# A change to a kernel

A Trainium2 kernel in raw Bass. Each change is traced through the code before it is run; then its result is given, and at the end why.

## The inputs

From the reference program:

~~~python
D_MODEL = 1024
BATCH = 1
SEQ = 512
DEPTH = 1
N_MEM = 256
SC_WIDTH = D_MODEL
SC_KERNEL = 3
CF_WIDTH = D_MODEL
CF_KERNEL = 31
XA_HEADS = 4
XA_HEAD_DIM = D_MODEL // XA_HEADS
PEER_HEADS = 8
PEER_NKEYS = 128
PEER_TOPK = 16
PEER_QDIM = 256
PEER_HALF = PEER_QDIM // 2
PEER_EXPERTS = PEER_NKEYS * PEER_NKEYS
PEER_CHUNK = 128
IN_COLS = 3 * SC_WIDTH + 2 * CF_WIDTH + 2 * D_MODEL
EPS = 1e-6
N_META = 16
D_FF = 2816
RET_HEADS = 4
RET_DK = 256
RET_DV = 512
RET_CHUNK = 128
ATT_HEADS = 8
ATT_DH = 128
IDX_HEADS = 8
IDX_DH = 64
TOPK_MAX = 256
DSA_QBLOCK = 32
ROPE_THETA = 10000.0
RET_QK = RET_HEADS * RET_DK
RET_V = RET_HEADS * RET_DV
ATT_W = ATT_HEADS * ATT_DH
IDX_Q = IDX_HEADS * IDX_DH
IN_SPLITS = (RET_QK, RET_QK, RET_V, RET_V, ATT_W, ATT_W, ATT_W, IDX_Q, IDX_DH, IDX_HEADS, D_MODEL, D_MODEL)
D_IN = sum(IN_SPLITS)
_drawn_inputs = setup_inputs
def setup_inputs(seed=0):
    out = dict(first_inputs(seed))
    for name, value in second_inputs(seed + 1).items():
        if name != "x":
            out[name + "_2"] = value
    return out
def setup_inputs(seed=0):
    import zlib
    import numpy as np
    out = dict(_drawn_inputs(seed))
    spreads = {}
    factors = {'cf_b_pw1': 3.134,
     'cf_ln_g': 2.995,
     'cf_ln_b': 3.303,
     'norm_xa_g': 5.986,
     'norm_mem_g': 5.062,
     'ffn1_norm_2': 5.226,
     'mix_norm_2': 3.769,
     'ffn2_norm_2': 7.048,
     'final_norm_2': 2.876}
    for name, (base, spread) in spreads.items():
        noise = np.random.default_rng([zlib.crc32(name.encode()), seed]).standard_normal(out[name].shape)
        drawn = base * np.exp(spread * noise) if base else spread * noise
        out[name] = __import__('jax').numpy.asarray(drawn.astype(out[name].dtype))
    for name, factor in factors.items():
        out[name] = (out[name] * factor).astype(out[name].dtype)
    return out
~~~

## The kernel

This version passes the check below. Parts that the changes do not touch are left out, as marked.

~~~python
from contextlib import ExitStack, contextmanager
from dataclasses import dataclass
import numpy as np
import concourse.bass as bass
from concourse import mybir
F32 = mybir.dt.float32
F32R = mybir.dt.float32r
BF16 = mybir.dt.bfloat16
U32 = mybir.dt.uint32
ACT = mybir.ActivationFunctionType
ALU = mybir.AluOpType
AX = mybir.AxisListType.X
P = 128
D = 1024
KT = D // P
S = 512
QT = S // P
META = 16
# ... lines 19 to 23 left out
XA_HEADS, XA_DT = 4, 2
XA_SCALE = 256 ** -0.5
PEER_HEADS, TOPK = 8, 16
# ... lines 27 to 29 left out
FT = FF // P
RET_HEADS, RET_DK, RET_DV = 4, 256, 512
# ... lines 32 to 37 left out
READY = 4
LOW = 6
SPLIT_BY_DVE = 6 * KT + READY + 3
# ... lines 41 to 58 left out
class Counter:
# ... lines 60 to 68 left out
    def value(self, shift=0):
        now = self.base + self.k + shift
        return now if self.i is None else self.i * self.per + now
# ... lines 72 to 75 left out
    def take(self):
        now = self.base + self.k
        self.k += 1
        slot, before = now % self.n, now // self.n
        if self.i is not None:
            assert self.per % self.n == 0
            before = self.i * (self.per // self.n) + before
        return self.first + slot, before
# ... lines 84 to 86 left out
class Chain(Counter):
    def __init__(self, eng, sem):
        super().__init__()
        self.eng, self.sem = eng, sem
    def step(self, ins):
        ins.then_inc(self.sem, 1)
        self.k += 1
    def wait(self, back=0):
        self.eng.wait_ge(self.sem, self.value(-back))
# ... lines 96 to 104 left out
HALF = S // 2
# ... lines 106 to 126 left out
FIRST = 128
QUERIES, OUTS = 6 * KT + 4 * KT + 8, 6 * KT + 4 * KT + 24
AGAIN = [*range(QUERIES, QUERIES + 8), *range(OUTS, FIRST)]
BLOCK1 = FIRST + len(AGAIN)
BLOCK2 = 4 * FT + 2 * 3 * KT + 5 + 12 * RET_HEADS + 6 * KT + 3 * ATT_HEADS
# ... lines 132 to 137 stand in the diff
def woven_by(t):
    if t < 0:
        return 0
# ... lines 141 to 173 left out
def choices_by(n):
    last = STEPS[-1] + STEP_LAG
    if n <= last:
        return (n + 1) * CHOICES // (last + 1)
    return min(3 * CHOICES, CHOICES + (n - last) * 2 * CHOICES // (PURE - 12 - last))
GATE_PICK = {next(n for n in range(PURE) if choices_by(n) >= (tt - 1) * CHOICES + GATE_STEP): tt
             for tt in range(1, QT)}
def columns(T):
    return [(c, min(P, T - c)) for c in range(0, T, P)]
def turned_columns(T):
    whole = [(P, 0, T // P)]
    return whole + [(T % P, T // P, T // P + 1)] if T % P else whole
class Banks:
    def __init__(self, uses, *banks):
        self.uses, self.banks, self.n = uses, banks, 0
    def take(self):
        b = self.banks[self.n % len(self.banks)]
        self.n += 1
        self.uses[b] += 1
        return b, self.uses[b] - 1
# ... lines 194 to 203 left out
    for c, _ in counters:
# ... lines 205 to 207 left out
def build(nc, slabs_d, xT_d, memT_d, metaT_d, vecs_d, consts_d, consts16_d, subk_d, wi_d, peer_uv_d, out_d,
          n_slabs):
    ctx = ExitStack()
    with ctx:
        def sb(name, shape, dt=F32):
            return ctx.enter_context(nc.sbuf_tensor(name, shape, dt))
        def sem(name):
            return ctx.enter_context(nc.semaphore(name))
        slab_h = sb("slabs_rounded", [P, READY, D], F32R)
        low_at = nc.sbuf_base
        raw = sb("raw_slabs", [P, LOW, D])
        slab_l = nc.alloc_sbuf_tensor_at("slabs_remainder", [P, LOW, D], F32R, offset=low_at).ap()
        xT = sb("xT", [P, KT, T2])
# ... lines 221 to 247 left out
        SQ = ARENA - KT * T2
        sq = Part(SQ)(KT, T2)
# ... lines 250 to 265 left out
        B2 = 2 * PEER_HEADS
# ... lines 267 to 298 left out
        N = KT * HALF
        xop_both = tuple(pairs[:, :, j * N:(j + 1) * N].rearrange("p h (k n) -> p k h n", k=KT) for j in range(2))
        xop = [tuple(pairs[:, g, j * N:(j + 1) * N].rearrange("p (k n) -> p k n", k=KT) for j in range(2))
# ... lines 302 to 326 left out
        subs = [part(B2, P), sub_1, late_subs[:, 0], late_subs[:, 1]]
# ... lines 328 to 417 left out
        psum = ctx.enter_context(nc.psum_tensor("psum", [P, 8, 512], F32))
        slab_landed = [sem(f"slab_landed_{s}") for s in range(LOW)]
        slab_rounded = sem("slab_rounded")
        slab_ready = [sem(f"slab_ready_{s}") for s in range(READY)]
        rounded = sem("activation_rounded")
        split = sem("activation_split")
        slab_used = sem("slab_used")
        bank_full = [sem(f"bank_full_{b}") for b in range(8)]
        bank_free = [sem(f"bank_free_{b}") for b in range(8)]
# ... lines 427 to 450 left out
        norm_out = sem("norm_done")
        cf_centred = sem("conformer_centred")
        cf_silu = sem("conformer_silu")
        merged_done = sem("merged_done")
# ... lines 455 to 460 stand in the diff
        uv_landed = [sem(f"uv_landed_{j}") for j in range(SLOTS)]
        dotted = sem("dots_done")
        uv_used = [sem(f"uv_used_{j}") for j in range(SLOTS)]
# ... lines 464 to 487 left out
        FULL = ((0, S),)
# ... lines 489 to 495 left out
        def _(sp):
            for n in range(SLABS):
                if n == 0:
                    sp.wait_ge(x_loaded[KT // 2 - 1], 16)
                if n >= LOW:
                    sp.wait_ge(slab_used, n - LOW + 2)
                sp.dma_start(raw[:, n % LOW, :], slabs_d[SOURCE[n]])\
                    .then_inc(slab_landed[n % LOW], 16)
            sp.wait_ge(norm_out, KT * NORMS)
# ... lines 505 to 508 left out
        def _(pe):
# ... lines 510 to 519 left out
            class Slab:
                def __init__(self):
                    self.low = (slabs.base + slabs.k) % LOW
                    assert slabs.i is None or slabs.per % LOW == 0
                    self.slot, n = slabs.take()
                    pe.wait_ge(slab_ready[self.slot], n + 1)
                    self.told = False
                def add(self, out, tile, x, start, stop, values=False, width=P):
                    mine = slice(tile * width, (tile + 1) * width)
                    wh, wl = slab_h[:, self.slot, mine], slab_l[:, self.low, mine]
                    xh, xl = x
                    for j, (w, y) in enumerate(((wh, xh), (wh, xl), (wl, xh))):
                        a, b = (y, w) if values else (w, y)
                        m = pe.matmul(out, a, b, start=start and j == 0, stop=stop and j == 2)
                        if not self.told:
# ... lines 535 to 540 stand in the diff
                splits[0] += n
                pe.wait_ge(split, splits[0])
            def coming(n=KT):
                splits[0] += n
                return splits[0] - n
            def product(rhs, parts=FULL, off=0, since=None):
                w = Slab()
                for a, n in parts:
                    b = claim(gm)
                    for k in range(KT):
                        if since is not None and a == 0:
                            pe.wait_ge(split, since + k + 1)
                        m = w.add(psum[:, b, 0:n], k, cols(rhs, k, off + a, off + a + n), k == 0, k == KT - 1)
                    m.then_inc(bank_full[b], 1)
            def grab(ring):
                b, n = ring.take()
                pe.wait_ge(bank_free[b], n + 1)
                return b, n
            def emptied(bn):
                pe.wait_ge(bank_free[bn[0]], bn[1] + 2)
            def half_product(x, since=None, per=1):
                bn = grab(gm)
                w = Slab()
                for k in range(KT):
# ... lines 565 to 570 stand in the diff
                sums[0] += 1
                pe.wait_ge(tiles_summed, sums[0])
                for a, n in parts:
                    b = claim(at)
                    pe.matmul(psum[:, b, 0:n], ones[:, :], norm_rs[:, a:a + n], start=True, stop=True)\
                        .then_inc(bank_full[b], 1)
            def mean_squares(T):
                sums[0] += 1
                pe.wait_ge(tiles_summed, sums[0])
                b = claim(at)
                for j, (c, n) in enumerate(columns(T)):
                    m = pe.matmul(psum[0:n, b, j:j + 1], norm_rs[:, c:c + n], ones[:, 0:1], start=True, stop=True)
                m.then_inc(bank_full[b], 1)
            def spread(T):
                spreads[0] += 1
                pe.wait_ge(norm_recip, spreads[0])
                b = claim(at)
                for j, (c, n) in enumerate(columns(T)):
                    m = pe.matmul(psum[:, b, c:c + n], turned_recip[0:n, j:j + 1].to_broadcast([n, P]),
                                  ident[0:n, 0:n], start=True, stop=True)
                m.then_inc(bank_full[b], 1)
            def norm(T=S):
                mean_squares(T)
                spread(T)
                return coming()
            for b in range(8):
                pe.sem_inc(bank_free[b], 1)
            pe.wait_ge(loaded, 16 * 2)
            since = norm()
            with repeat(pe, 2, [(slabs, 24), (gm, 24)]):
                for c in range(4):
                    for j in range(6):
                        product(op, since=None if c or j else since)
# ... lines 604 to 609 left out
            mean_squares(S)
            since = coming()
            for i in range(4):
                for c in range(2):
                    product(op)
                    if i == c == 0:
                        spread(S)
                for c in range(2):
                    product(cfs, since=None if i or c else since)
            since = coming()
            for m in range(KT):
                product(op, since=None if m else since)
                if m == 1:
                    mean_squares(MEM)
                if m == 2:
                    spread(MEM)
            of_memory = coming()
            key_banks, query_banks, value_banks, turned_banks, sub_banks = {}, {}, {}, {}, {}
# ... lines 628 to 634 stand in the diff
                    w = Slab()
                    for j in range(KT // 2):
                        k = s * KT // 2 + j
                        for t, (b, _) in enumerate(banks):
                            m = w.add(psum[:, b, 0:256], j, cols(memN, k, t * P, (t + 1) * P), k == 0, k == KT - 1,
                                      True, 256)
                            if k == KT - 1:
                                m.then_inc(bank_full[b], 1)
            def head_scores(g, n):
                for d in range(XA_DT):
                    emptied(key_banks[n, d])
                    emptied(query_banks[n, d])
                b = claim(at)
                for j in range(2):
                    for d in range(XA_DT):
                        m = pe.matmul(psum[:, b, j * MEM:(j + 1) * MEM],
                                      xq[g][:, n, d * HALF + j * P:d * HALF + (j + 1) * P],
                                      xk[:, n, d * MEM:(d + 1) * MEM], start=d == 0, stop=d == XA_DT - 1)
                m.then_inc(bank_full[b], 1)
            def head_turned(g, n):
                pe.wait_ge(xa_probs, XA_HEADS * g + n + 1)
                b, _ = turned_banks[n] = grab(at)
# ... lines 657 to 660 left out
                m.then_inc(bank_full[b], 1)
            def head_sums(g, n):
# ... lines 663 to 666 left out
                for e in range(XA_DT):
# ... lines 668 to 670 left out
                m.then_inc(bank_full[b], 1)
            def subscores(g, j):
                emptied(sub_banks[j])
                b = claim(at)
                for t in range(2):
                    m = pe.matmul(psum[:, b, t * P:(t + 1) * P], pq[g][:, j % 4, t * P:(t + 1) * P],
# ... lines 677 to 683 stand in the diff
                for q in range(2):
                    b = claim(at)
                    for k in range(4):
                        m = pe.transpose(psum[:, b, k * P:(k + 1) * P], normed[:, 4 * q + k, t * P:(t + 1) * P],
                                         ident[:, :])
                    m.then_inc(bank_full[b], 1)
            head_key(0, 0)
            mean_squares(S)
            head_key(0, 1)
            spread(S)
            of_stream = coming()
            for n in range(1, XA_HEADS):
                for d in range(XA_DT):
                    head_key(n, d)
            for n in range(XA_HEADS):
                for d in range(XA_DT):
# ... lines 700 to 715 left out
            since = coming(XA_HEADS)
            out = Slab()
            b = claim(gm)
            for k in range(KT):
                if k == 6:
                    head_sums(0, 3)
                if k % 2 == 0:
                    pe.wait_ge(split, since + k // 2 + 1)
                m = out.add(psum[:, b, 0:HALF], k, cols(xop[0], k, 0, HALF), k == 0, k == KT - 1)
# ... lines 725 to 731 stand in the diff
            subscores(0, B2 - 1)
            assert slabs.value() == FIRST
            stream_rows(sq, 0)
            stream_rows(sq, 1)
            for n in range(XA_HEADS):
                for d in range(XA_DT):
                    head_query(1, n, d)
            def second_half():
# ... lines 740 to 762 left out
                since = coming(XA_HEADS)
# ... lines 764 to 773 left out
                since = coming()
# ... lines 775 to 790 left out
            def weigh(n):
# ... lines 792 to 796 left out
                for q in range(2):
# ... lines 798 to 802 left out
                    if p == PICKS - 1:
                        m.then_inc(bank_full[b], 1)
                if p < PICKS - 1:
                    m.then_inc(uv_used[slot], 1)
            def turn_rows(sums, turned):
                for q in range(2):
# ... lines 809 to 814 left out
                    m.then_inc(bank_full[b], 1)
# ... lines 816 to 839 left out
            def one(x, off, n, bank, col=0, since=None, per=1, tell=True):
                w = slab()
                for k in range(KT):
                    if since is not None and k % per == 0:
                        pe.wait_ge(split, since + k // per + 1)
                    m = w.add(psum[:, bank, col:col + n], k, cols(x, k, off, off + n), k == 0, k == KT - 1)
                if tell:
                    m.then_inc(bank_full[bank], 1)
# ... lines 848 to 853 left out
            def rows_of(x, off, meta, before=None):
                banks = [grab(gm), grab(gm)]
                m_bank = grab(at) if meta else None
                for s in range(KT // 2):
# ... lines 858 to 860 left out
                    for j in range(2):
                        k = 2 * s + j
                        how = (k == 0, k == KT - 1, True, S)
                        if meta:
                            m = w.add(psum[:, m_bank[0], :], j, cols(x, k, 0, P), *how)
                            if k == KT - 1:
                                m.then_inc(bank_full[m_bank[0]], 1)
                        for tt, (b, _) in enumerate(banks):
                            m = w.add(psum[:, b, :], j, cols(x, k, off + tt * P, off + (tt + 1) * P), *how)
                            if k == KT - 1:
                                m.then_inc(bank_full[b], 1)
                return banks + ([m_bank] if meta else [])
            def swiglu(x, hid, T):
                since = norm(T)
# ... lines 875 to 877 left out
                since = coming(FT)
                for c in range(KT):
                    b = claim(gm)
                    for s, nk in enumerate((8, 8, 6)):
                        w = slab()
                        for k in range(nk):
                            f = 8 * s + k
                            if c == 0:
                                pe.wait_ge(split, since + f + 1)
                            m = w.add(psum[:, b, 0:T], k, cols(hid, f, 0, T), f == 0, f == FT - 1)
                    m.then_inc(bank_full[b], 1)
            def mixer(h, r):
                x, nq = r.op, len(h.judged) * P
                since = norm(h.T)
# ... lines 892 to 900 left out
                m.then_inc(bank_full[b], 1)
                def index_scores():
# ... lines 903 to 905 left out
                    for j, tt in enumerate(h.judged):
                        w = (h.first + tt + 1) * P
                        g = 2 if 2 * w <= 512 else 1
                        for head in range(0, IDX_HEADS, g):
# ... lines 910 to 916 left out
                            m.then_inc(bank_full[b], 1)
                            yield
                def head_sums(i):
# ... lines 920 to 923 left out
                    m.then_inc(bank_full[b], 1)
# ... lines 925 to 931 left out
                for i in range(RET_HEADS):
# ... lines 933 to 951 left out
                    for s in range(-1, len(keys)):
# ... lines 953 to 961 left out
                        if c or s == len(keys) - 1:
                            m.then_inc(bank_full[b], 1)
# ... lines 964 to 967 left out
                    for e in range(4):
# ... lines 969 to 976 left out
                        if e % 2:
                            m.then_inc(bank_full[b], 1)
# ... lines 979 to 982 left out
                since = coming(2 * RET_HEADS)
                for c in range(KT):
# ... lines 985 to 987 left out
                    for s in range(2):
                        w = slab()
                        for k in range(KT):
                            if c == 0 and k % 2 == 0:
                                pe.wait_ge(split, since + 4 * s + k // 2 + 1)
                            m = w.add(psum[:, b, col:col + HALF], k, cols(r.yr_s, 8 * s + k, 0, HALF), s + k == 0,
                                      s == 1 and k == KT - 1)
                    if c % 2:
                        m.then_inc(bank_full[b], 1)
# ... lines 997 to 1003 left out
                def head_scores(i):
                    pe.wait_ge(att_rope, 2 * (ATT_HEADS * h.n + i + 1))
                    own = r.ak[:, i % 2]
                    for pieces in score_pieces(h):
# ... lines 1008 to 1016 left out
                        m.then_inc(bank_full[b], 1)
# ... lines 1018 to 1020 left out
                for i in range(ATT_HEADS):
# ... lines 1022 to 1027 left out
                    for pieces in turned_pieces(h):
# ... lines 1029 to 1032 left out
                        m.then_inc(bank_full[turned[-1][0]], 1)
# ... lines 1034 to 1037 left out
                    m.then_inc(bank_full[turned[-1][0]], 1)
# ... lines 1039 to 1051 left out
                    m.then_inc(bank_full[b], 1)
                    if i + 2 == ATT_HEADS:
                        one(x, h.off, HALF, claim(gm))
                for y in (r.opn, r.opm):
                    since = coming(KT // 2)
# ... lines 1057 to 1068 left out
            totals.append((slabs.value(), *uses))
        @block.scalar
        def _(act):
# ... lines 1072 to 1078 left out
            def full(bn):
                act.wait_ge(bank_full[bn[0]], bn[1] + 1)
                return bn[0]
# ... lines 1082 to 1085 left out
            def round_(dst, src):
                act.activation(dst, src, ACT.Copy).then_inc(rounded, 1)
            ahead = Ahead()
            def split_ahead(n=1):
                for _ in range(n):
                    if ahead.i is None and ahead.base + ahead.k >= SLABS:
                        return
                    j, r = ahead.slot()
# ... lines 1094 to 1100 stand in the diff
                T = parts[-1][0] + parts[-1][1]
                for k in range(KT):
                    split_ahead(first[k] if first else 0)
                    if here and k % 2 == 0:
                        act.wait_ge(here[k // 2], 16)
                    for b, n in made[k] if made else ():
                        act.wait_ge(bank_free[b], n + 2)
                    if after_norm:
                        act.wait_ge(norm_out, KT * (norms[0] - 1) + k + 1)
                    act.activation(squares[:, k, 0:T], src[:, k, off:off + T], ACT.Square).then_inc(norm_sq, 1)
                    split_ahead(then[k] if then else 0)
                split_ahead(last)
                at.take(), at.take()
                turned_roots(T)
                if dst:
                    for k in range(KT):
                        if k in between:
                            between[k]()
                        act.wait_ge(norm_out, KT * (norms[0] - 1) + k + 1)
                        round_(tile_of(dst[0], k, T), as_tile_of(dst[0], sq[:, k, 0:T]))
                    splits[0] += KT
                    act.wait_ge(split, splits[0])
            for k in range(0, KT, 2):
                act.dma_start(xT[:, k:k + 2, META:T2], xT_d[:, k:k + 2, :]).then_inc(x_loaded[k // 2], 16)
            act.dma_start(vecs[:, :], vecs_d).then_inc(loaded, 16)
            act.dma_start(fixed[:, :], consts_d[:, 0:FIXED]).then_inc(loaded, 16)
            act.dma_start(xT[:, :, 0:META], metaT_d).then_inc(mem_loaded, 16)
            norm(xT, off=META, last=1, here=x_loaded, between={0: lambda: split_ahead(READY - 1)})
            with repeat(act, 2, [(gm, 24), (ahead, 24)]) as i:
                for c in range(4):
# ... lines 1131 to 1136 left out
                    act.activation(xs[:, c % 2, :], psum[:, b, :], ACT.Copy).then_inc(bank_free[b], 1)
# ... lines 1138 to 1151 left out
            for k in range(KT):
                if k in (0, 4):
                    split_ahead()
                act.wait_ge(norm_out, KT * (norms[0] - 1) + k + 1)
# ... lines 1156 to 1176 left out
            made = [[gm.take()] for _ in range(KT)]
# ... lines 1178 to 1180 left out
            def head_key(n, d):
                b = full(gm.take())
                act.activation(xk[:, n, d * MEM:(d + 1) * MEM], psum[:, b, 0:MEM], ACT.Copy).then_inc(bank_free[b], 1)
# ... lines 1184 to 1192 left out
            def head_exps(g, n, bn):
                b = bn[0]
                act.wait_ge(xa_bias, XA_HEADS * g + n + 1)
# ... lines 1196 to 1199 left out
                act.wait_ge(xa_exp, 2 * (XA_HEADS * g + n + 1))
                act.sem_inc(bank_free[b], 1)
            def head_turned(g, n):
                b = full(at.take())
                act.activation(xpt[g][:, n % 2, :], psum[:, b, :], ACT.Copy).then_inc(bank_free[b], 1)
# ... lines 1205 to 1210 left out
            norm(xT, off=META, dst=xop_both, made=made, then=(0,) * 4 + (1, 1, 1, 0),
# ... lines 1212 to 1214 left out
            for n in range(XA_HEADS):
                for d in range(XA_DT):
# ... lines 1217 to 1230 left out
            head_sums(0, 2)
            head_turned(0, 3)
            head_sums(0, 3)
# ... lines 1234 to 1240 stand in the diff
            def stream_rows(rows):
                for row_of in rows:
                    for q in range(2):
# ... lines 1244 to 1254 stand in the diff
                for d in range(XA_DT):
                    head_query(1, n, d)
            def second_half():
# ... lines 1258 to 1285 left out
                for k in range(KT + 1):
# ... lines 1287 to 1289 left out
                    if k:
                        act.wait_ge(bank_free[before[0]], before[1] + 2)
                        act.activation(squares_b[:, k - 1, :], xT[:, k - 1, META + HALF:T2], ACT.Square)                            .then_inc(norm_sq, 1)
# ... lines 1293 to 1302 left out
                for k in range(KT):
                    act.wait_ge(norm_out, KT * (norms[0] - 1) + k + 1)
# ... lines 1305 to 1343 left out
            def take_sums(tt, sums, turned):
                for q in range(2):
                    b = full(sums[q])
                    if q:
                        act.sem_inc(uv_used[(tt * PICKS + PICKS - 1) % SLOTS], 1)
                    if turned:
                        pb, pn = turned[q]
                        act.wait_ge(bank_full[pb], pn + 1)
# ... lines 1352 to 1390 left out
            def square(dst, k, x0, n):
                act.activation(dst[:, k, 0:n], xT[:, k, x0:x0 + n], ACT.Square).then_inc(norm_sq, 1)
# ... lines 1393 to 1395 left out
            def round_normed(dst, src, n):
                for k in range(KT):
                    act.wait_ge(norm_out, KT * (norms[0] - 1) + k + 1)
# ... lines 1399 to 1425 left out
            def load(dst, col, done):
                act.dma_start(dst, consts_d[:, col:col + dst.shape[1]]).then_inc(done, 16)
            def mixer(h, r):
# ... lines 1429 to 1455 left out
                for i in range(RET_HEADS):
# ... lines 1457 to 1480 left out
                    for tt in range(2):
                        b = full(banks[tt])
                        act.activation(r.rv[:, tt, :], psum[:, b, :], ACT.Copy).then_inc(bank_free[b], 1)
                    if h.off:
                        b = full(meta)
                        act.activation(r.rvm, psum[0:META, b, :], ACT.Copy).then_inc(bank_free[b], 1)
# ... lines 1487 to 1496 left out
                    for e in range(2):
# ... lines 1498 to 1500 left out
                        act.activation(r.ry[:, 2 * e:2 * e + 2, :], y, ACT.Copy).then_inc(bank_free[b], 1)
# ... lines 1502 to 1569 left out
                for i in range(ATT_HEADS):
# ... lines 1571 to 1584 left out
                    act.activation(r.aptm, psum[0:META, b, 0:HALF], ACT.Copy).then_inc(bank_free[b], 1)
# ... lines 1586 to 1589 left out
                    act.activation(r.oT[:, i, :], psum[:, b, 0:HALF], ACT.Copy).then_inc(bank_free[b], 1)
# ... lines 1591 to 1610 left out
            for h, r in zip(HALVES, rooms):
# ... lines 1612 to 1618 left out
                for k in range(KT):
                    act.wait_ge(norm_out, KT * (norms[0] - 1) + k + 1)
# ... lines 1621 to 1646 left out
                if h.n == 0:
                    act.wait_ge(norm_out, KT * norms[0])
# ... lines 1649 to 1652 left out
        def _(dve):
# ... lines 1654 to 1658 left out
            def sync_apart():
                sync()
                dve.sem_inc(dve_passed, 1)
            def full(bn):
                dve.wait_ge(bank_full[bn[0]], bn[1] + 1)
                return bn[0]
            def remainder(dst, src, high):
                splits.k += 1
                dve.wait_ge(rounded, splits.value())
                dve.tensor_tensor(dst, src, high.bitcast(F32), ALU.subtract).then_inc(split, 1)
# ... lines 1669 to 1680 left out
            def turned_mean(T):
# ... lines 1682 to 1686 left out
                dve.sem_inc(bank_free[b], 1)
                dve.sem_inc(norm_mean, 1)
            def turned_reciprocal(T):
# ... lines 1690 to 1694 left out
                dve.sem_inc(norm_recip, 1)
            def norm(src, dst, gain, parts=FULL, off=0, dst_off=0, pair=None, squares=sq,
                     between={}):
                T = parts[-1][0] + parts[-1][1]
                for k in range(squared[0], KT):
                    sum_square(k, T, squares)
                squared[0] = 0
                turned_mean(T)
                turned_reciprocal(T)
                by = full(at.take())
                def rest(k):
                    if pair:
                        remainder(tile_of(pair[1], k, T), as_tile_of(pair[1], dst[:, k, 0:T]), tile_of(pair[0], k, T))
                for k in range(KT):
                    if k in between:
                        between[k]()
                    dve.scalar_tensor_tensor(out=dst[:, k, dst_off:dst_off + T], in0=src[:, k, off:off + T],
                                             scalar=vec(gain, k), in1=psum[:, by, 0:T], op0=ALU.mult, op1=ALU.mult)\
                        .then_inc(norm_out, 1)
                    if k:
                        rest(k - 1)
                norms[0] += 1
                dve.wait_ge(norm_out, KT * norms[0])
                dve.sem_inc(bank_free[by], 1)
                rest(KT - 1)
            def add_to_stream(scale=1.0, parts=FULL, off=META, summing=True, squares=sq):
                T = parts[-1][0] + parts[-1][1]
                for k in range(KT):
                    for a, n in parts:
                        b = full(gm.take())
                        x = xT[:, k, off + a:off + a + n]
# ... lines 1726 to 1735 left out
            dve.sem_inc(merged_done, 1)
            step(dve.memset(cfp[:, :, 0:CF_K - 1], 0.0))
            step(dve.memset(scp[:, :, 0:SC_K - 1], 0.0))
            sync()
            norm(xT, sq, "norm_mix", off=META, pair=op, between={0: lambda: dve.wait_ge(loaded, 16 * 2)})
            def slab_remainder(q):
                j, r = q % READY, q % LOW
                dve.wait_ge(slab_rounded, q + 1)
                dve.tensor_tensor(slab_l[:, r, :], raw[:, r, :], slab_h[:, j, :].bitcast(F32), ALU.subtract)\
                    .then_inc(slab_ready[j], 1)
            for q in range(READY, 2 * READY):
                slab_remainder(q)
            def gated(k):
                b = full(gm.take())
                dve.tensor_tensor(merged[:, k, :], psum[:, b, :], merged[:, k, :], ALU.mult).then_inc(bank_free[b], 1)
            for c in range(KT):
# ... lines 1752 to 1769 left out
                dve.sem_inc(scy_made, 1)
# ... lines 1771 to 1860 left out
            def head_rest(n, g, bn):
                b = full(bn)
                two = slice(2 * n, 2 * n + 2)
                remainder(xop[g][1][:, two, :], psum[:, b, :].rearrange("p (e n) -> p e n", e=2), xop[g][0][:, two, :])
                dve.wait_ge(split, splits.value())
                dve.sem_inc(bank_free[b], 1)
            norm(xT, sq, "norm_xa", off=META, pair=xop_both)
            skip(gm, 2 * XA_HEADS * XA_DT)
# ... lines 1869 to 1883 left out
            skip(at, 1)
            head_values(3)
            head_rest(2, 0, at.take())
            skip(at, 1)
# ... lines 1888 to 1894 stand in the diff
                some, rows = slice(h0, h1), slice(2 * h0, 2 * h1)
                four = [P, h1 - h0, TOPK, TOPK]
                tk_in = subs[tt]
                for q in halves_here:
# ... lines 1899 to 1913 left out
                cand = subs[tt].rearrange("p (h a) n -> p h (a n)", h=PEER_HEADS)
# ... lines 1915 to 1940 left out
                if h1 == PEER_HEADS:
                    dve.sem_inc(gate_in, 1)
# ... lines 1943 to 1971 left out
            def make_gates(tt):
# ... lines 1973 to 1977 left out
                sync()
                step(dve.tensor_tensor(gates[:, tt, :].rearrange("p (h k) -> p h k", h=PEER_HEADS),
                                       pk.fin_e, pk.fin_r.unsqueeze(2).to_broadcast([P, PEER_HEADS, TOPK]), ALU.mult))
# ... lines 1981 to 1995 stand in the diff
            skip(gm, XA_HEADS * XA_DT)
            drained(at)
            make_gates(0)
            dve.sem_inc(picked, 1)
# ... lines 2000 to 2009 left out
            def add_rows(tt, turned):
                for q in range(2):
                    b = full(turned[q])
                    x = xT[:, 4 * q:4 * q + 4, META + tt * P:META + (tt + 1) * P]
                    dve.tensor_tensor(x, psum[:, b, :].rearrange("p (k n) -> p k n", k=4), x, ALU.add)\
                        .then_inc(bank_free[b], 1)
            def choose_all():
                for tt in range(1, QT):
                    yield from choose(tt, 0, PEER_HEADS)
            def second_half():
                def point(s):
                    slab_remainder(FIRST + 8 + s + 2)
                head_max(0, 1)
                yield
# ... lines 2024 to 2031 stand in the diff
                head_max(2, 1)
                yield
                first = at.take()
# ... lines 2035 to 2071 left out
                def normed(a, b):
                    for k in range(a, b):
                        dve.scalar_tensor_tensor(out=normed_b[:, k, :], in0=xT[:, k, META + HALF:T2],
                                                 scalar=vec("norm_peer", k), in1=psum[:, by, 0:HALF], op0=ALU.mult,
                                                 op1=ALU.mult).then_inc(norm_out, 1)
# ... lines 2077 to 2083 left out
                dve.wait_ge(norm_out, KT * norms[0])
                dve.sem_inc(bank_free[by], 1)
# ... lines 2086 to 2090 left out
                def sub_scores(j):
                    b = full(at.take())
                    dve.tensor_copy(late_subs[:, :, j, :], psum[:, b, 0:2 * P].rearrange("p (t n) -> p t n", t=2))\
                        .then_inc(bank_free[b], 1)
# ... lines 2095 to 2110 left out
            choosing, made = choose_all(), 0
            turned = None
            for n in range(PURE):
# ... lines 2114 to 2119 left out
                while made < choices_by(n):
                    next(choosing)
                    made += 1
                    if made % CHOICES == 0:
                        sync()
                        dve.sem_inc(picked, 1)
# ... lines 2126 to 2149 left out
            def add_sums(tt, sums):
                before = last_row[0]
                dve.wait_ge(uv_used[before % SLOTS], before // SLOTS + 1)
                for q in range(2):
                    b = full(sums[q])
                    if q:
                        dve.sem_inc(uv_used[(tt * PICKS + PICKS - 1) % SLOTS], 1)
# ... lines 2157 to 2214 left out
            def mixer(h, r):
# ... lines 2216 to 2218 left out
                def rope_blocks(dst, src, n, off, times):
# ... lines 2220 to 2230 left out
                    dve.sem_inc(idx_rope, 1)
                dve.wait_ge(index_loaded, 48 * (h.n + 1))
                nq = len(judged) * P
                for d in range(2):
# ... lines 2235 to 2239 left out
                    dve.sem_inc(bank_free[b], 1)
# ... lines 2241 to 2245 left out
                dve.sem_inc(bank_free[b], 1)
# ... lines 2247 to 2276 left out
                def index_done():
# ... lines 2278 to 2288 left out
                    dve.sem_inc(index_scored, 1)
# ... lines 2290 to 2296 left out
                def rope_pair(dst, banks, n, off):
# ... lines 2298 to 2307 left out
                    for b in banks:
                        dve.sem_inc(bank_free[b], 1)
# ... lines 2310 to 2312 left out
                    dve.sem_inc(ret_rope, 1)
                def finish_head(i):
# ... lines 2315 to 2320 left out
                    dve.sem_inc(ret_ms, 1)
# ... lines 2322 to 2433 left out
                def rope_halves(dst, b, t, n, off):
# ... lines 2435 to 2439 left out
                    dve.sem_inc(bank_free[b], 1)
                    step(dve.tensor_tensor(dst, dst, t, ALU.add))
                    sync()
                    dve.sem_inc(att_rope, 1)
# ... lines 2444 to 2504 left out
                for c in range(4):
# ... lines 2506 to 2513 left out
                    dve.sem_inc(bank_free[b], 1)
# ... lines 2515 to 2519 left out
                for c in range(4):
# ... lines 2521 to 2523 left out
                    x = xT[:, 2 * c:2 * c + 2, h.x0 + h.off:h.x0 + h.T]
# ... lines 2525 to 2530 left out
            for h, r in zip(HALVES, rooms):
                if h.n:
                    gm, at = Banks(uses, 0, 1, 2, 3), Banks(uses, 4, 5, 6, 7)
                norm(xT, xT, "final1", ((0, HALF),), h.x0 + h.off, dst_off=h.x0 + h.off, squares=r.squares)
                swiglu("ffn1", h.x0, h.T, r, r.op, r.squares)
                norm(xT, r.late, "mix2", ((0, h.T),), h.x0, pair=r.op, squares=r.squares_op)
                mixer(h, r)
                swiglu("ffn2", h.x0 + h.off, HALF, r, r.opn, r.squares_op)
                norm(xT, r.late, "final2", ((0, HALF),), h.x0 + h.off, squares=r.squares_op)
            totals.append((SLABS, *uses))
        @block.gpsimd
        def _(pool):
            def remainders(a, b):
                for n in range(a, b):
                    one_remainder(n)
            def one_remainder(n):
                j, r = n % READY, n % LOW
                pool.wait_ge(slab_rounded, n + 1)
# ... lines 2549 to 2555 stand in the diff
                if p == 0:
                    pool.wait_ge(picked, tt + 1)
                if turn:
                    pool.wait_ge(uv_used[slot], turn)
                pool.sem_inc(pool_passed, 1)
# ... lines 2561 to 2659 left out
    at = TABLES
# ... lines 2661 to 2685 left out
        "xT": tiles(ins["x"][0]),
# ... lines 2687 to 2701 left out
~~~

## The check

Each version is built for the chip and then run in the instruction-level simulator with its race detector on. The run must end, and the outputs must be finite and agree with the reference within bounds. A version can fail by a data race, a semaphore race, a deadlock, NaN or inf, wrong values, a read of memory that it has not written, or a refusal by the build. The simulator fills memory that was never written with NaN and refuses most reads of bytes that still belong to an earlier tile. The race detector takes semaphore waits and drains, with what follows from them, as order. Queue order serves between TensorE's matmuls and transposes, except in the row-tile case below; on another engine it does not order a compute instruction's write after an earlier compute instruction's read, whatever the distance. It also counts as data races, when nothing orders them, two engines on one PSUM bank and 32-partition quadrant, reads included; two matmuls from different row tiles of one tiling mode into one bank and quadrant; and two Pool instructions in which different Q7 cores both read or both write the same 16 partitions, the cores being counted from each operand's start partition. A wait on an engine's compute instruction covers its earlier compute instructions. Most reads of SBUF or PSUM bytes last written under another tensor's name are refused, padding included.

## Change 1, to the kernel above

~~~diff
--- before.py
+++ after.py
@@ -132,6 +132,8 @@
 SLABS = BLOCK1 + 2 * BLOCK2
 SOURCE = [*range(FIRST), *AGAIN, *range(FIRST, FIRST + BLOCK2), *range(FIRST, FIRST + BLOCK2)]
 assert len(SOURCE) == SLABS
+WHOLE = range(FIRST - 2 * PEER_HEADS, FIRST + XA_HEADS * XA_DT)
+NORMS_BEFORE_PEER = 3
 UP_AND_DOWN = 2 * FT + 3 * KT
 PURE = 2 * PICKS
 WOVEN = 2 * PICKS
@@ -455,6 +457,7 @@
         xa_bias = sem("xa_negative_max")
         xa_exp = sem("xa_exp")
         xa_probs = sem("xa_probs")
+        sub_copied = sem("peer_sub_scores_copied")
         gate_in = sem("peer_gate_shifted")
         gate_exp = sem("peer_gate_exp")
         picked = sem("peer_picked")
@@ -535,6 +538,12 @@
                             m.then_inc(slab_used, 1)
                             self.told = True
                     return m
+                def add_whole(self, out, tile, x, start, stop):
+                    m = pe.matmul(out, raw[:, self.low, tile * P:(tile + 1) * P], x, start=start, stop=stop)
+                    if not self.told:
+                        m.then_inc(slab_used, 1)
+                        self.told = True
+                    return m
             def cols(x, k, a, b):
                 return tuple(t[:, k, a:b] for t in x)
             def await_split(n=KT):
@@ -565,6 +574,15 @@
                     if since is not None and k % per == 0:
                         pe.wait_ge(split, since + k // per + 1)
                     m = w.add(psum[:, bn[0], 0:HALF], k, cols(x, k, 0, HALF), k == 0, k == KT - 1)
+                m.then_inc(bank_full[bn[0]], 1)
+                return bn
+            def whole_product(off, since=None):
+                bn = grab(gm)
+                w = Slab()
+                for k in range(KT):
+                    if since is not None:
+                        pe.wait_ge(norm_out, since + k + 1)
+                    m = w.add_whole(psum[:, bn[0], 0:HALF], k, sq[:, k, off:off + HALF], k == 0, k == KT - 1)
                 m.then_inc(bank_full[bn[0]], 1)
                 return bn
             def column_sums(parts=FULL):
@@ -628,7 +646,10 @@
             def head_key(n, d):
                 key_banks[n, d] = half_product(memN, None if n or d else of_memory)
             def head_query(g, n, d):
-                query_banks[n, d] = half_product(xop[g], None if g or n or d else of_stream)
+                if g:
+                    query_banks[n, d] = whole_product(HALF)
+                else:
+                    query_banks[n, d] = half_product(xop[g], None if n or d else of_stream)
             def head_values(n):
                 banks = value_banks[n] = [grab(gm) for _ in range(MT)]
                 for s in range(2):
@@ -677,7 +698,10 @@
                                   subk[:, j % 2, :], start=True, stop=True)
                 m.then_inc(bank_full[b], 1)
             def peer_query(g, j, since):
-                sub_banks[j] = half_product(xop[g], None if j else since)
+                if g:
+                    sub_banks[j] = half_product(xop[g], None if j else since)
+                else:
+                    sub_banks[j] = whole_product(0, None if j else since)
                 if j:
                     subscores(g, j - 1)
             def stream_rows(normed, t):
@@ -725,7 +749,9 @@
             m.then_inc(bank_full[b], 1)
             for _ in range(KT - 1):
                 half_product(xop[0])
-            since = norm(HALF)
+            mean_squares(HALF)
+            spread(HALF)
+            since = KT * NORMS_BEFORE_PEER
             pe.wait_ge(subk_loaded, 16)
             for j in range(B2):
                 peer_query(0, j, since)
@@ -1094,7 +1120,11 @@
                     act.wait_ge(slab_landed[r], ahead.landed())
                     if ahead.reused():
                         act.wait_ge(slab_used, ahead.value(2 - READY))
-                    act.activation(slab_h[:, j, :], raw[:, r, :], ACT.Copy).then_inc(slab_rounded, 1)
+                    if ahead.i is None and ahead.value() in WHOLE:
+                        act.sem_inc(slab_rounded, 1)
+                        act.sem_inc(slab_ready[j], 1)
+                    else:
+                        act.activation(slab_h[:, j, :], raw[:, r, :], ACT.Copy).then_inc(slab_rounded, 1)
                     ahead.k += 1
             def norm(src, parts=FULL, off=0, dst=op, made=None, after_norm=False, squares=sq, first=(), then=(),
                      between={}, last=0, here=None):
@@ -1234,7 +1264,7 @@
             splits[0] += XA_HEADS
             split_ahead()
             act.dma_start(subk, subk_d).then_inc(subk_loaded, 16)
-            norm(xT, ((0, HALF),), off=META, dst=xop[0], made=[[gm.take()] for _ in range(KT)], then=(1,) * 7 + (0,))
+            norm(xT, ((0, HALF),), off=META, dst=None, made=[[gm.take()] for _ in range(KT)], then=(1,) * 7 + (0,))
             def peer_query(g, j):
                 b = full(gm.take())
                 act.activation(pq[g][:, j % 4, :], psum[:, b, 0:HALF], ACT.Copy).then_inc(bank_free[b], 1)
@@ -1244,11 +1274,19 @@
                         b = full(at.take())
                         act.activation(row_of[:, q * 512:(q + 1) * 512], psum[:, b, :], ACT.Copy)\
                             .then_inc(bank_free[b], 1)
+            def sub_scores(j):
+                b = full(at.take())
+                for t in range(2):
+                    act.activation(subs[t][:, j, :], psum[:, b, t * P:(t + 1) * P], ACT.Copy).then_inc(sub_copied, 1)
+                act.wait_ge(sub_copied, 2 * j + 2)
+                act.sem_inc(bank_free[b], 1)
             for j in range(B2):
                 peer_query(0, j)
-                at.take()
+                if j:
+                    sub_scores(j - 1)
                 if ahead.value() < FIRST + READY - 1:
                     split_ahead()
+            sub_scores(B2 - 1)
             assert ahead.value() == FIRST + READY - 1, ahead.value()
             stream_rows(hrow[0:2])
             for n in range(XA_HEADS):
@@ -1888,7 +1926,7 @@
             head_rest(3, 0, at.take())
             add_to_stream(parts=((0, HALF),))
             drained(gm)
-            norm(xT, sq, "norm_peer", ((0, HALF),), off=META, pair=xop[0])
+            norm(xT, sq, "norm_peer", ((0, HALF),), off=META)
             def choose(tt, h0, h1):
                 pk = picking[min(tt, 1)]
                 halves_here, heads = range(2 * h0, 2 * h1), range(h0, h1)
@@ -1981,15 +2019,9 @@
                 sync()
                 dve.sem_inc(gates_made, 1)
             for j in range(B2):
-                gm.take()
-                bn = at.take()
-                b = full(bn)
-                step(dve.tensor_copy(subs[0][:, j, :], psum[:, b, 0:P]))
-                step(dve.tensor_copy(subs[1][:, j, :], psum[:, b, P:2 * P]))
-                sync()
-                dve.sem_inc(bank_free[b], 1)
+                gm.take(), at.take()
                 if j % 2:
-                    dve.wait_ge(bank_free[b], bn[1] + 2)
+                    dve.wait_ge(sub_copied, 2 * j + 2)
                     for _ in choose(0, j // 2, j // 2 + 1):
                         pass
             skip(at, 4)
@@ -2024,8 +2056,10 @@
                 head_max(1, 1)
                 yield
                 head_probs(0, 1)
+                slab_remainder(FIRST + 8)
                 yield
                 head_probs(1, 1)
+                slab_remainder(FIRST + 9)
                 skip(at, 1)
                 yield
                 skip(at, 1)
@@ -2549,7 +2583,7 @@
                 pool.tensor_tensor(slab_l[:, r, :], raw[:, r, :], slab_h[:, j, :].bitcast(F32), ALU.subtract)\
                     .then_inc(slab_ready[j], 1)
             remainders(0, READY)
-            remainders(SPLIT_BY_DVE, FIRST + 8 + 2)
+            remainders(SPLIT_BY_DVE, WHOLE[0])
             for n in range(QT * PICKS):
                 tt, p = divmod(n, PICKS)
                 slot, turn = n % SLOTS, n // SLOTS
~~~

### Trace

1. Inventory, in diff order.
   - Constants: `WHOLE = range(112, 136)`, `NORMS_BEFORE_PEER = 3`, and a new semaphore `sub_copied`.
   - `add_whole`: one fp32 matmul from `raw[:, low, ...]`, incrementing `slab_used`.
   - `whole_product`: takes a gm bank, waits on `norm_out`, reads `sq[:, k, off:off+256]`.
   - `head_query` (g=1) and `peer_query` (g=0) use it. The PE peer norm drops `coming()` and sets `since = KT * NORMS_BEFORE_PEER`.
   - Act: `split_ahead` replaces rounding of WHOLE slabs by two `sem_inc`s. The peer norm gets `dst=None`, and `sub_scores` copies into `subs`.
   - DVE: the peer norm loses its pair, the copies go, and `slab_remainder(136)` and `(137)` are added.
   - Pool: `remainders` stops at 112.

2. Slab numbering. `FIRST` is 128, so the 16 peer queries take slabs 112..127 and the eight g=1 head queries take 128..135. That is exactly WHOLE. The Pool range formerly ended at 138 exclusive. The new end of 112 leaves 112..135 needing no remainder, and 136 and 137 go to DVE. `point(s)` starts at 138 for s=0, so each slab has one maker.

3. Operands. `raw` and `sq` are both F32, and the output is 256 fp32 columns, half a bank. `raw` is written by the SP DMA under its own name. `slab_l` shares its bytes, but no remainder is made for WHOLE slabs, so the last writer before the read is the DMA under `raw`. The landing is covered: Act waits `slab_landed[r]`, then increments `slab_ready[j]`, which `Slab()` awaits.

4. Is raw reused too soon? For slab n, SP waits `slab_used >= n - 6 + 2`, which is n-4. That means first matmuls through slab n-5 are done, hence slab n-6 is finished in PE order. For n=118 the value is 114: slab 113 has begun and 112 is over. The first `add_whole` matmul carries the increment, so the count still rises once per slab.

5. `slab_ready` increments. Slab 112 uses slot 0, whose earlier increment is Pool's for 108. Act first waits `slab_used >= 110`, which needs slab 109's first matmul, after PE's wait for 108. The order holds.

6. `slab_rounded` increments. Act rounds slab 111 with `.then_inc(slab_rounded, 1)`. The closing assertion of 131, with 16 loop splits and 7 norm splits, places slabs 111 and 112 in the norm loop, with one Square between them. The waits before 112's `sem_inc` are a landing, `slab_used >= 110` and a `bank_free` for an out product. None names the completion of 111's activation. Pool waits `slab_rounded >= 112` for slab 111. The Trainium skill's PSUM page says a sequencer increment waits only for dispatch of earlier engine instructions, not for completion. The passing code waits for its own count before such increments, as with `sync()` and then `dve.sem_inc`. So 112's increment can meet 111's wait on the chip. The check's rule that a wait on an engine's compute instruction covers its earlier compute instructions may hide this one. It stays open as a possible fault.

7. Split accounting. PE drops `coming()`, Act with `dst=None` adds no `splits` and no `rounded`, and DVE without `pair` makes no remainder. The three sides drop by the same 8.

8. Sub-score copies. In `peer_query(0, j)` PE issues product j and then `subscores(j-1)`. Act copies product j and then bank at(j-1). At j=0 there is none, and `sub_scores(15)` closes after the loop. Each gives two `sub_copied` increments, and at j=1 DVE waits for 4. Act waits 2j+2 on its own count before freeing the bank, so that release is drained. Act's `at.take()` calls number 16 as before, and DVE still takes 16. The earlier tenant of `subs` is in left-out lines and is not judged.

9. Second-half reads of `sq`. The `norm_xa` norm writes 512 columns, and the peer norm and its squares touch only 0:256. `whole_product(HALF)` reads 256:512, written by the xa norm. By then PE has awaited later `norm_out` values or remainders, so these reads are ordered.

10. First-half reads of `sq`. `whole_product(0, since)` waits `norm_out >= since + k + 1` with since = 8·3 = 24, so 25..32. Does the peer norm start its increments at 24? The norms before it can be counted on PE:
    - `norm()` at the start, with DVE's `norm_mix`;
    - `mean_squares(S)` with `spread(S)` in the loop feeding `cfs`, the conformer norm;
    - `mean_squares(MEM)` with `spread(MEM)`, the memory norm;
    - `mean_squares(S)` with `spread(S)` after `head_key(0, 0)`, which is `norm_xa`.

    That is four. The DVE lines for the conformer and memory are left out, so each must be tested for `norm_out`.

11. Conformer: after its four-trip loop Act runs eight tiles under `act.wait_ge(norm_out, KT * (norms[0] - 1) + k + 1)`, outside `norm()`. Act's first norm had already waited all 8 of the mix norm, so this per-tile wait has a purpose only if the conformer also increments `norm_out`. Memory: PE takes a KT-wide `coming()` fed by the same mean and spread, the shape of DVE's `norm`, where every tile has `.then_inc(norm_out, 1)`. The printed evidence therefore gives 8·4 = 32 before the peer norm, whose tiles are 33..40.

12. With since = 24, the k=0 wait of 25 and the k=7 wait of 32 are both met by the xa norm. PE has passed `spread(HALF)`, which waits `norm_recip`. DVE raises that before any peer tile and then waits for the spread bank before writing `sq[:, k, 0:256]`. `grab(gm)` and `subk_loaded` say nothing of those writes. The removed `coming()` waited on `split`, whose producer followed the norm's write and Act's rounding. Nothing now orders PE's read of `sq[:, 0, 0:256]` after DVE's write, or even clearly after Act's Square values are replaced. The two overlap on essentially every schedule.

13. Weighing. The peer read of `sq` before its norm is written is a data race between PE and DVE, resting on four norms preceding it. The `slab_rounded` increment of step 6 is the rival and would show as a semaphore race, slightly earlier, if the detector treats Act's `sem_inc` as undrained. The bank, slab and split counts close. The forecast is a data race on `sq`.

Verdict before the run: it fails with a data race (chance of passing: 22 in 100).

### Result

The version failed with a semaphore race.

~~~text
SemaphoreRace: Activation (I-21600) increments semaphore 106:slab_rounded from 112 to 113 and is not ordered after Pool (I-36219)'s wait for it >= 111, which can be met by Activation (I-21590) (incremented it to 111) and also by this update: on hardware the wait may pass after either.
~~~

## Trying a fix

Step 6 names it: `act.sem_inc(slab_rounded, 1)`, 112 to 113 for slab 112, follows no completed roundings; Pool's wait for 111 belongs to slab 110. Act must await its own count first. Step 12's likely early `sq` read is mended too, through the spread bank's release.

~~~diff
--- before.py
+++ after.py
@@ -134,5 +134,4 @@
 assert len(SOURCE) == SLABS
 WHOLE = range(FIRST - 2 * PEER_HEADS, FIRST + XA_HEADS * XA_DT)
-NORMS_BEFORE_PEER = 3
 UP_AND_DOWN = 2 * FT + 3 * KT
 PURE = 2 * PICKS
@@ -577,10 +576,8 @@
                 m.then_inc(bank_full[bn[0]], 1)
                 return bn
-            def whole_product(off, since=None):
+            def whole_product(off):
                 bn = grab(gm)
                 w = Slab()
                 for k in range(KT):
-                    if since is not None:
-                        pe.wait_ge(norm_out, since + k + 1)
                     m = w.add_whole(psum[:, bn[0], 0:HALF], k, sq[:, k, off:off + HALF], k == 0, k == KT - 1)
                 m.then_inc(bank_full[bn[0]], 1)
@@ -603,9 +600,11 @@
                 spreads[0] += 1
                 pe.wait_ge(norm_recip, spreads[0])
-                b = claim(at)
+                bn = grab(at)
+                b = bn[0]
                 for j, (c, n) in enumerate(columns(T)):
                     m = pe.matmul(psum[:, b, c:c + n], turned_recip[0:n, j:j + 1].to_broadcast([n, P]),
                                   ident[0:n, 0:n], start=True, stop=True)
                 m.then_inc(bank_full[b], 1)
+                return bn
             def norm(T=S):
                 mean_squares(T)
@@ -702,5 +701,5 @@
                     sub_banks[j] = half_product(xop[g], None if j else since)
                 else:
-                    sub_banks[j] = whole_product(0, None if j else since)
+                    sub_banks[j] = whole_product(0)
                 if j:
                     subscores(g, j - 1)
@@ -751,6 +750,6 @@
                 half_product(xop[0])
             mean_squares(HALF)
-            spread(HALF)
-            since = KT * NORMS_BEFORE_PEER
+            emptied(spread(HALF))
+            since = None
             pe.wait_ge(subk_loaded, 16)
             for j in range(B2):
@@ -1122,4 +1121,5 @@
                         act.wait_ge(slab_used, ahead.value(2 - READY))
                     if ahead.i is None and ahead.value() in WHOLE:
+                        act.wait_ge(slab_rounded, ahead.value())
                         act.sem_inc(slab_rounded, 1)
                         act.sem_inc(slab_ready[j], 1)
~~~

Before slab 112's increment Act waits for 112, so every counted rounding is complete and the increment is ordered behind them. DVE frees the spread bank only after all eight peer tiles, so PE reads finished `sq` without a norm count. Neither wait depends on later work of its engine. The remaining risk is a hidden fault over the earlier tenant of `subs`, or over later writers of `sq` columns 256 to 511, both in left-out lines. Chance of passing: 66 in 100.

The patched version passed the check.

The run confirms that the patched version passes the check; it was not run on a chip. Awaiting 112 cures the `slab_rounded` fault. The cause's "follows no completed roundings" is wrong: `slab_used >= 110` already proves the rounding of slab 109. The early `sq` read rests on left-out norms, and no run tested that hunk alone. It gives up the tile-by-tile overlap of PE with the peer norm.

## Why change 1 failed

The deciding rule is on the Trainium skill's PSUM page: a sequencer instruction waits for dispatch of earlier engine instructions, not for their completion. Before the change every increment of `slab_rounded` came with the completion of an Act activation, in slab order, so none could overtake an earlier slab's. Slab 112's bare increment was ordered neither after Pool's wait for 111 nor after the rounding of slab 110, which that wait counts. A chip could be harmed: Pool could subtract `slab_h[:, 2, :]` before slab 110 is rounded into it.

The trace in hindsight. Step 6 found the mechanism and step 13 ranked it second. Step 6 said "The check's rule that a wait on an engine's compute instruction covers its earlier compute instructions may hide this one", but its own list shows no wait that covers slab 111's activation, neither on it nor on a later Act compute instruction, so that rule could not hide it. Step 13 then kept the race conditional on how the detector treats Act's `sem_inc`, though the page cited in step 6 settles it for the chip, and the check takes semaphore waits and drains as order: no drain, and no wait that covers slab 110's or 111's activation, stood before the bare increment. Step 6 named only slab 111's wait. Applying `slab_used >= 110` would have shown that slab 110's wait is exposed too; that is the one reported.

Steps 10 to 12 are not decided by the runs. The first stopped at the `slab_rounded` increment, which Act makes before PE's first whole read, of slab 112. The patched version waits for the release of the spread bank, which is right whether three or four norms come before the peer norm. Step 12's "essentially every schedule" was not run.

To carry over. When a counted engine instruction is replaced by a bare `sem_inc` on the same semaphore, find the newest earlier instruction whose completion the issuing engine has proven. A wait on a higher count that should be met by the increments before the bare one can be met early by it, unless the bare increment is ordered after that wait.
